# A change to a kernel

A Trainium2 kernel in raw Bass. Each change is traced through the code before it is run; then its result is given, and at the end why.

## The inputs

From the reference program:

~~~python
D_MODEL = 1024
BATCH = 1
SEQ = 1024
DEPTH = 1
DEC_BATCH = 1
DEC_SEQ = 64
PAST_LEN = 512
CHUNK = 64
EPS = 1e-6
BRANCH_W = D_MODEL // 2
GLA_HEADS = 4
GLA_DK = BRANCH_W // 8
GLA_DV = BRANCH_W // GLA_HEADS
GLA_LOWRANK = 16
GLA_TAU = 16.0
GDN_HEADS = 4
GDN_DK = BRANCH_W // GDN_HEADS
GDN_DV = BRANCH_W // GDN_HEADS
CONV_W = 4
S5_WIDTH = BRANCH_W
S5_GROUP = 16
S5_GROUPS = S5_WIDTH // S5_GROUP
S5_STATE = 64
GLA_QK = GLA_HEADS * GLA_DK
GLA_V = GLA_HEADS * GLA_DV
GDN_QK = GDN_HEADS * GDN_DK
GDN_V = GDN_HEADS * GDN_DV
GDN_CONV_CH = 2 * GDN_QK + GDN_V
IN_SIZES = (GLA_QK, GLA_QK, GLA_V, GLA_V, GLA_LOWRANK, GDN_CONV_CH, GDN_HEADS, GDN_HEADS, GDN_V, S5_WIDTH)
D_IN = 2 * GLA_QK + 2 * GLA_V + GLA_LOWRANK + GDN_CONV_CH + 2 * GDN_HEADS + GDN_V + S5_WIDTH
MOE_GROUPS = 4
EXPERTS_PER_GROUP = 4
N_EXPERTS = MOE_GROUPS * EXPERTS_PER_GROUP
TOP_K = 2
D_FF_EXPERT = D_MODEL // 4
kernel_name = 'hybrid_gla_gdn_s5_hmoe_streaming_step'
~~~

The reference program's inputs, by name, type and shape:

~~~text
x_prompt: float32 [1, 1024, 1024]
x_sample: float32 [1, 64, 1024]
c_prompt: float32 [1, 1024]
c_sample: float32 [1, 1024]
state_gla: float32 [1, 1, 4, 64, 128]
state_gdn: float32 [1, 1, 4, 128, 128]
cache_gdn_conv: float32 [1, 1, 3, 1536]
state_s5_re: float32 [1, 1, 32, 64]
state_s5_im: float32 [1, 1, 32, 64]
norm1_w: float32 [1, 1024]
norm2_w: float32 [1, 1024]
final_norm_w: float32 [1024]
w_ada: float32 [1, 1024, 6144]
b_ada: float32 [1, 6144]
w_in: float32 [1, 1024, 4120]
w_alpha_up: float32 [1, 16, 256]
b_alpha: float32 [1, 256]
gla_norm_w: float32 [1, 128]
conv_w: float32 [1, 4, 1536]
gdn_a_log: float32 [1, 4]
gdn_dt_bias: float32 [1, 4]
gdn_norm_w: float32 [1, 128]
s5_a_re: float32 [1, 32, 64]
s5_a_im: float32 [1, 32, 64]
s5_log_dt: float32 [1, 32]
s5_b_re: float32 [1, 32, 64, 16]
s5_b_im: float32 [1, 32, 64, 16]
s5_c_re: float32 [1, 32, 16, 64]
s5_c_im: float32 [1, 32, 16, 64]
s5_d: float32 [1, 512]
w_glu: float32 [1, 512, 512]
b_glu: float32 [1, 512]
w_br_a: float32 [1, 512, 1024]
w_br_b: float32 [1, 512, 1024]
w_br_c: float32 [1, 512, 1024]
w_gate: float32 [1, 1024, 3072]
b_gate: float32 [1, 3072]
w_out: float32 [1, 1024, 1024]
w_route_group: float32 [1, 1024, 4]
b_route_group: float32 [1, 4]
w_route_expert: float32 [1, 1024, 16]
b_route_expert: float32 [1, 16]
w_exp_gate: float32 [1, 16, 1024, 256]
w_exp_up: float32 [1, 16, 1024, 256]
w_exp_down: float32 [1, 16, 256, 1024]
~~~

## The kernel

This version passes the check below. Parts that the changes do not touch are left out, as marked.

~~~python
from contextlib import ExitStack
import numpy as np
import concourse.bass as bass
import concourse.mybir as mybir
F32 = mybir.dt.float32
I32 = mybir.dt.int32
U32 = mybir.dt.uint32
ALU = mybir.AluOpType
ACT = mybir.ActivationFunctionType
AX = mybir.AxisListType
P = 128
D = 1024
KD = D // P
SEQ = 1024
DEC = 64
TOK = SEQ + DEC
NT = 9
TP = NT * P
# ... lines 19 to 21 left out
KB = BR // P
HEADS = 4
GDK = 64
DV = 128
LOWR = 16
TAU = 16.0
CONVCH = 3 * BR
NCV = CONVCH // P
CW = 4
# ... lines 31 to 40 left out
FF = D // 4
MT = 32
COL = dict(qa=0, ka=256, va=512, ga=1024, aa=1536, qkv=1552, beta=3088, a=3092, gb=3096, u=3608)
PIECES = [(0, 364), (364, 364), (728, 360)]
# ... lines 45 to 51 left out
def stage_start(nc, g, d):
    with ExitStack() as ctx:
        def sb(name, shape, dt=F32):
            return ctx.enter_context(nc.sbuf_tensor(name, shape, dt))
        def sem(name):
            return (g.kept if name in SOFTWARE_DMA else ctx).enter_context(nc.semaphore(name))
# ... lines 58 to 65 left out
        ada_w = sb("ada_w", [P, 3, KD, 512])
        mod_rows = sb("mod_rows", [2, 6 * D])
# ... lines 68 to 73 stand in the diff
        norm_loaded = sem("norm_loaded")
        ada_loaded = [sem(f"ada_loaded{b}") for b in range(3)]
        masks_done = sem("masks_done")
        pad_zero = sem("pad_zero")
        ssq_done = sem("ssq_done")
        std_done = sem("std_done")
        rstd_done = sem("rstd_done")
        hat_done = sem("hat_done")
        turned = sem("turned")
        h_raw = sem("h_raw")
        silu_done = sem("silu_done")
# ... lines 85 to 89 left out
        scale_done = sem("scale_done")
# ... lines 91 to 97 left out
        def _(sp):
            sp.dma_start(c_cols[:, :, 0], d["c_prompt"][0].rearrange("(k p) -> p k", p=P),
                         allow_slow_non_contiguous=True).then_inc(c_loaded, 16)
            sp.dma_start(c_cols[:, :, 1], d["c_sample"][0].rearrange("(k p) -> p k", p=P),
                         allow_slow_non_contiguous=True).then_inc(c_loaded, 16)
# ... lines 103 to 114 left out
        def _(pool):
# ... lines 116 to 124 left out
            for t, op, step, cm in ((g.ident, ALU.is_equal, 1, -1), (g.upto, ALU.is_ge, 1, -1), (g.after, ALU.is_gt, -1, 1)):
                pool.wait_ge(masks_done, n)
                nc.gpsimd.affine_select(out=t[:], in_=t[:], compare_op=op, fill=0.0, base=0,
                                        pattern=[[step, P]], channel_multiplier=cm).then_inc(masks_done, 1)
# ... lines 129 to 236 left out
        def sb(name, shape, dt=F32):
            return ctx.enter_context(nc.sbuf_tensor(name, shape, dt))
        def sem(name):
            return ctx.enter_context(nc.semaphore(name))
# ... lines 241 to 267 left out
        loaded = sem("s5_loaded")
        b_loaded = sem("s5_b_loaded")
        c_loaded = sem("s5_c_loaded")
        step = sem("s5_step")
# ... lines 272 to 490 left out
        def sb(name, shape, dt=F32):
            return ctx.enter_context(nc.sbuf_tensor(name, shape, dt))
        def sem(name):
            return ctx.enter_context(nc.semaphore(name))
# ... lines 495 to 499 left out
        before = before_space[:].rearrange("p (n r a) -> p n r a", r=2, a=PAIRS)
# ... lines 501 to 507 left out
        v_done = sem("s5_v_done")
# ... lines 509 to 512 left out
        gate_done = sem("s5_gate_done")
# ... lines 514 to 517 left out
        stored = sem("s5_stored")
        ps = [ctx.enter_context(nc.psum_tensor(f"s5_ps{b}", [P, 512], F32)) for b in range(8)]
# ... lines 520 to 660 left out
def stage_glu(nc, g, d):
    with ExitStack() as ctx:
        def sb(name, shape):
            return ctx.enter_context(nc.sbuf_tensor("glu_" + name, shape, F32))
        w = sb("w", [P, KB, BR])
        w_br = sb("w_br", [P, KB, D])
        bias = sb("bias", [P, KB])
        gate = sb("gate", [P, KB, PW])
        loaded, br_loaded, psum, gate_done, done, br_psum, mixed = (ctx.enter_context(nc.semaphore(f"glu_{n}")) for n in (
            "loaded", "br_loaded", "psum", "gate_done", "done", "br_psum", "mixed"))
        ps = [ctx.enter_context(nc.psum_tensor(f"glu_ps{b}", [P, 512], F32)) for b in range(8)]
# ... lines 672 to 741 left out
        bias = ctx.enter_context(nc.sbuf_tensor(f"{name}_b_gate", [P, KD], F32))
        gate = [ctx.enter_context(nc.sbuf_tensor(f"{name}_gate{b}", [P, PW], F32)) for b in range(3)]
        def sem(what):
            return ctx.enter_context(nc.semaphore(f"{name}_{what}"))
# ... lines 746 to 749 left out
        gate_done = sem("gate_done")
        gated = sem("gated")
# ... lines 752 to 757 left out
        def cols(j, base=0):
# ... lines 759 to 820 left out
        def sb(name, shape, dt=F32):
            return ctx.enter_context(nc.sbuf_tensor(name, shape, dt))
        def sem(name):
            return ctx.enter_context(nc.semaphore("gla_" + name))
# ... lines 825 to 843 left out
        state = [sb(f"gla_state{b}", [P, 2, DV]) for b in range(2)]
        state_mid = resets[:, 0:4 * DV].rearrange("p (c a v) -> p c a v", c=2, a=2)
        o_sq = sb("gla_o_sq", [P, DV])
        ssq = sb("gla_ssq", [P, NT * HEADS])
        std = sb("gla_std", [P, NT * HEADS])
        in_loaded = [sem(f"in_loaded{b}") for b in range(7)]
        in_psum, in_done = sem("in_psum"), sem("in_done")
        loaded, pads, pre_psum, pre_done, soft, rel_done, exp_done, q_done, k_done, factors_done = (sem(n) for n in (
            "loaded pads pre_psum pre_done soft rel_done exp_done q_done k_done factors_done").split())
        k_turned, k_rows_done, att_psum, att_done, ds_psum, mid_done, scaled, state_done = (sem(n) for n in (
            "k_turned k_rows_done att_psum att_done ds_psum mid_done scaled state_done").split())
        o_psum, o_done, ssq_done, std_done, rstd_done, gated, o_turned, branch_done, stored, step = (sem(n) for n in (
            "o_psum o_done ssq_done std_done rstd_done gated o_turned branch_done stored step").split())
        ps = [ctx.enter_context(nc.psum_tensor(f"gla_ps{b}", [P, 512], F32)) for b in range(8)]
# ... lines 858 to 860 left out
        w_in = rows_view(d["w_in"][0])
# ... lines 862 to 1102 left out
def stage_gdn_in(nc, g, d, out):
    with ExitStack() as ctx:
        def sb(name, shape, dt=F32):
            return ctx.enter_context(nc.sbuf_tensor("cv_" + name, shape, dt))
        def sem(name):
            return ctx.enter_context(nc.semaphore("cv_" + name))
        S0 = SEQ + 2 * (CW - 1)
# ... lines 1110 to 1146 stand in the diff
                sp.dma_start(taps[:, :, t], d["conv_w"][0, t].rearrange("(k p) -> p k", p=P), allow_slow_non_contiguous=True).then_inc(loaded, 16)
# ... lines 1148 to 1158 stand in the diff
                    sp.dma_start(out["conv"][who][0, 0, t].rearrange("(k p) -> p k", p=P), tails[:, :, who, t],
                                 allow_slow_non_contiguous=True).then_inc(stored, 16)
# ... lines 1161 to 1172 stand in the diff
                    pool.wait_ge(tails_done, j - 1)
# ... lines 1174 to 1179 stand in the diff
                nc.gpsimd.tensor_copy(tails[:, j, 0], src)
                nc.gpsimd.tensor_copy(tails[:, j, 1], raw[:, j % 2, RAW - CW + 1:RAW]).then_inc(tails_done, 1)
        @block.tensor
        def _(pe):
            def turn_v(j):
                pe.wait_ge(silu_done, 2 * (j + 1))
                if j == V0:
# ... lines 1187 to 1198 stand in the diff
                    if j:
                        pe.wait_ge(raw_done, 4 * (j - 1) + n + (2 if n == 2 else 1))
# ... lines 1201 to 1226 stand in the diff
                act.wait_ge(conv, CW * (j + 1))
                dst = g.gdn_qk[:, j] if j < V0 else v_cols[:, j % 2]
                if j >= V0 + 2:
# ... lines 1230 to 1235 stand in the diff
                    act.wait_ge(tails_done, j - 1)
                for n, (at, width) in enumerate(PIECES):
                    act.wait_ge(psum, 3 * j + n + 1)
# ... lines 1239 to 1264 stand in the diff
                nc.vector.tensor_scalar(a, raw[:, j % 2, 0:RUN], taps[:, j, 0:1], None, ALU.mult).then_inc(conv, 1)
# ... lines 1266 to 1283 stand in the diff
            return ctx.enter_context(nc.sbuf_tensor("gd_" + name, list(shape), F32))
# ... lines 1285 to 1298 stand in the diff
        att = [sb(f"att{b}") for b in range(2)]
# ... lines 1300 to 1307 left out
        xt = [sb(f"xt{b}") for b in range(2)]
# ... lines 1309 to 1319 stand in the diff
        S = {n: sem(n) for n in names}
        ps = [ctx.enter_context(nc.psum_tensor(f"gd_ps{b}", [P, HEADS, P], F32)) for b in range(8)]
        block = ctx.enter_context(nc.Block())
        q_all, k_all = g.gdn_qk[:, 0:HEADS], g.gdn_qk[:, HEADS:2 * HEADS]
        def heads(mask):
            return mask.unsqueeze(1).broadcast_to([P, HEADS, P])
        def per_head(cols, n=P):
            return cols.unsqueeze(2).broadcast_to([n, HEADS, P])
# ... lines 1328 to 1331 left out
        def rows(c):
# ... lines 1333 to 1340 stand in the diff
                    sp.wait_ge(S["gate_psum"], NT * (c - 1))
                sp.dma_start(w_gate[:, c % 2], gate_view[:, :, P * c:P * c + P]).then_inc(S[f"gate_w{c % 2}"], 16)
            sp.wait_ge(S["state"], 16)
            sp.dma_start(out["gdn"][0][0, 0].rearrange("h k v -> k h v"), state[0][:]).then_inc(S["stored"], 16)
            sp.wait_ge(S["stored"], 16)
            sp.dma_start(state[0][:], d["state_gdn"][0, 0].rearrange("h k v -> k h v")).then_inc(S["state_in"], 16)
            sp.wait_ge(S["state"], 17)
            sp.dma_start(out["gdn"][1][0, 0].rearrange("h k v -> k h v"), state[1][:]).then_inc(S["stored"], 16)
# ... lines 1349 to 1376 stand in the diff
                nc.gpsimd.tensor_tensor(steps[:], heads(g.after[:]), per_head(log_g[:, i]), ALU.mult).then_inc(S["steps"], 1)
                pool.wait_ge(S["dec_exp"], 2 * i + 1)
                nc.gpsimd.tensor_tensor(decay_t[:], decay_t[:], heads(g.upto[:]), ALU.mult).then_inc(S["dec_mask"], 1)
                pool.wait_ge(S["dec_exp"], 2 * i + 2)
                nc.gpsimd.tensor_tensor(decay[:], decay[:], heads(g.after[:]), ALU.mult).then_inc(S["dec_mask"], 1)
                pool.wait_ge(S["a"], i + 1)
                nc.gpsimd.tensor_tensor(x[1][:], a_mat[:], heads(blocks[:, 0]), ALU.mult).then_inc(S["d"], 1)
                pool.wait_ge(S["d"], i + 1)
# ... lines 1385 to 1399 stand in the diff
            for i in range(NT):
# ... lines 1401 to 1415 left out
                for q in range(PER_TILE):
                    c, t = JOBS[PER_TILE * i + q]
                    last = nc.scalar.activation(g.gate_rows(t)[:, P * c:P * c + P], ps[7][:, q], ACT.Copy)
                last.then_inc(S["gate_out"], 1)
                for name, bank in (("p16", 1), ("p32", 0), ("p64", 3)):
                    act.wait_ge(S[name + "_psum"], i + 1)
# ... lines 1422 to 1443 stand in the diff
                if i:
                    dve.wait_ge(S["wk_psum"], i)
                nc.vector.tensor_tensor(k_in[:], ps[0][:], per_head(beta_grow[:, i]), ALU.mult).then_inc(S["k_in"], 1)
                nc.vector.tensor_tensor(k_out[b][:], ps[0][:], per_head(grow[:, 1, i]), ALU.mult).then_inc(S["k_out"], 1)
# ... lines 1448 to 1523 left out
        def _(pe):
            def product(bank, lhs, rhs, done, rowsl=slice(0, P), start=True):
                for h in range(HEADS):
                    last = nc.tensor.matmul(ps[bank][rowsl, h], lhs(h), rhs(h), start=start and h == 0, stop=h == HEADS - 1,
                                            skip_group_check=True)
# ... lines 1529 to 1532 left out
            def gate(i, q):
# ... lines 1534 to 1537 left out
                if i >= 2 and q == 0:
                    pe.wait_ge(S["state"], 2 * (i - 1))
                for k in range(KD):
# ... lines 1541 to 1547 stand in the diff
                                        start=q == 0, stop=q == 3, skip_group_check=True)
            last.then_inc(S["pre_psum"], 1)
            pe.wait_ge(S["grow_done"], 1)
# ... lines 1551 to 1616 left out
            def solve(i, c):
# ... lines 1618 to 1622 left out
                if c == 0:
                    pe.wait_ge(S["v_in"], i + 1)
                    if i:
                        pe.wait_ge(S["u_out"], 2 * i)
                    product(4, of(solve_t[b]), of(v_in[b]), None)
# ... lines 1628 to 1635 stand in the diff
                if i:
# ... lines 1637 to 1661 left out
def stage_gdn_out(nc, g, d):
    with ExitStack() as ctx:
        def sb(name, shape):
            return ctx.enter_context(nc.sbuf_tensor("go_" + name, shape, F32))
# ... lines 1666 to 1677 stand in the diff
        def _(sp):
            sp.dma_start(norm_col[:], d["gdn_norm_w"][0].rearrange("(p o) -> p o", o=1), allow_slow_non_contiguous=True).then_inc(loaded, 16)
        @block.tensor
        def _(pe):
            for i in range(NT):
                n = P if i < NT - 1 else DEC
                pe.wait_ge(gated, i + 1)
                if i == 0:
                    pe.wait_ge(gate_done, NT)
                if i >= 4:
                    pe.wait_ge(done, i - 3)
                for h in range(HEADS):
                    last = nc.tensor.transpose(ps[4 + i % 4][:, P * h:P * h + n], g.gdn_v[0:n, i, DV * h:DV * h + DV], g.ident[0:n, 0:n])
# ... lines 1691 to 1709 stand in the diff
                act.wait_ge(turned, i + 1)
                nc.scalar.activation(g.branch[:, :, P * i:P * i + n], ps[4 + i % 4][:].rearrange("p (h t) -> p h t", h=HEADS)[:, :, 0:n],
# ... lines 1712 to 1721 stand in the diff
                for h in range(HEADS):
                    o = g.gdn_v[0:n, i, DV * h:DV * h + DV]
                    last = nc.vector.scalar_tensor_tensor(o, o, std[0:n, HEADS * i + h:HEADS * i + h + 1], gate[0:n, i, DV * h:DV * h + DV],
                                                          ALU.mult, ALU.mult)
                last.then_inc(gated, 1)
# ... lines 1727 to 1730 left out
def stage_project(nc, g, d):
    with ExitStack() as ctx:
        def sb(name, shape):
            return ctx.enter_context(nc.sbuf_tensor("pj_" + name, shape, F32))
        def sem(name):
            return (g.kept if name in SOFTWARE_DMA else ctx).enter_context(nc.semaphore("pj_" + name))
# ... lines 1737 to 1744 left out
        square = sb("square", [P, D])
        ssq = sb("ssq", [P, NT])
        std = sb("std", [P, NT])
        rstd = sb("rstd", [P, NT])
        logits = sb("logits", [NL, 2, P])
        S = {n: sem(n) for n in ("w_loaded x_loaded rows_loaded route_loaded pads scale added ssq std rstd scaled h2 stored0 stored1 stored2 "
                                 "proj_psum gated turned h2t logit_psum logit_out logit_turned").split()}
        stored = [S["stored0"], S["stored1"], S["stored2"]]
        ps = [ctx.enter_context(nc.psum_tensor(f"pj_ps{b}", [P, 512], F32)) for b in range(8)]
# ... lines 1754 to 1814 left out
                nc.vector.scalar_tensor_tensor(rows[:, 1, who], rows[:, 1, who], 1.0, norm_row[:], ALU.add, ALU.mult).then_inc(S["scale"], 1)
# ... lines 1816 to 1826 left out
                    nc.vector.tensor_tensor(branch_sum[0:n, i % 2, half], ps[2 * (i % 2) + c][0:n], rows[0:n, 0, who, half], ALU.mult).then_inc(S["gated"], 1)
# ... lines 1828 to 1839 left out
                nc.vector.scalar_tensor_tensor(h2[:, i % 3], x1[:, i], rstd[:, i:i + 1], rows[:, 1, who], ALU.mult, ALU.mult).then_inc(S["scaled"], 1)
# ... lines 1841 to 1868 left out
        def sb(name, shape, dt=F32):
            return ctx.enter_context(nc.sbuf_tensor("rt_" + name, shape, dt))
        def sem(name):
            return (g.kept if name in SOFTWARE_DMA else ctx).enter_context(nc.semaphore("rt_" + name))
        before = sb("before", [P, P])
# ... lines 1874 to 1885 left out
        top = sb("top", [P, 2, NT])
# ... lines 1887 to 1897 left out
        S = {n: sem(n) for n in "step made zero_stored exp_done psum scattered slot_rows turned".split()}
        ps = [ctx.enter_context(nc.psum_tensor(f"rt_ps{b}", [P, 512], F32)) for b in range(3)]
# ... lines 1900 to 1939 left out
            nc.tensor.transpose(ps[2][:, 0:MT], slot_rows[:], g.ident[0:MT, 0:MT]).then_inc(S["turned"], 1)
# ... lines 1941 to 2009 left out
        def sb(name, shape):
            return ctx.enter_context(nc.sbuf_tensor("ex_" + name, shape, F32))
        def sem(name):
            return (g.kept if name in SOFTWARE_DMA else ctx).enter_context(nc.semaphore("ex_" + name))
        w_in = sb("w_in", [P, 2, 2, KD, FF])
# ... lines 2015 to 2020 left out
        S = {n: sem(n) for n in "in_loaded0 in_loaded1 down_loaded0 down_loaded1 x_loaded0 x_loaded1 turned xt_out gu_psum silu hid down_psum y_out stored0 stored1".split()}
        pair = lambda name: (S[name + "0"], S[name + "1"])
        in_loaded, down_loaded, x_loaded, stored = pair("in_loaded"), pair("down_loaded"), pair("x_loaded"), pair("stored")
        ps = [ctx.enter_context(nc.psum_tensor(f"ex_ps{b}", [P, 512], F32)) for b in range(8)]
# ... lines 2025 to 2180 left out
        def sb(name, shape):
            return ctx.enter_context(nc.sbuf_tensor("co_" + name, shape, F32))
        def sem(name):
            return (g.kept if name in SOFTWARE_DMA else ctx).enter_context(nc.semaphore("co_" + name))
        rows = sb("rows", [P, 3, 2, D])
        weights = sb("weights", [P, 2, 2, P])
        gated = sb("gated", [P, 2, D])
        gain = sb("gain", [P, 2, D])
        final_w = sb("final_w", [P, D])
        square = sb("square", [P, D])
        ssq = sb("ssq", [P, NT])
        std = sb("std", [P, NT])
        rstd = sb("rstd", [P, NT])
        S = {n: sem(n) for n in "gathered0 gathered1 gathered2 gains_loaded weights psum gated added ssq std rstd y stored".split()}
        gathered = [S[f"gathered{b}"] for b in range(3)]
        ps = [ctx.enter_context(nc.psum_tensor(f"co_ps{b}", [P, 512], F32)) for b in range(4)]
# ... lines 2197 to 2275 left out
                    nc.vector.tensor_tensor(gated[0:n, i % 2, half], ps[2 * (i % 2) + c][0:n], gain[0:n, who, half], ALU.mult).then_inc(S["gated"], 1)
# ... lines 2277 to 2290 left out
def build(nc, d, out):
    g = Shared()
    out = dict(y=out[0:2], gla=(out[2], out[7]), gdn=(out[3], out[8]), conv=(out[4], out[9]), s5=(out[5:7], out[10:12]))
    with ExitStack() as ctx:
        g.kept = ctx.enter_context(ExitStack())
        def sb(name, shape, stack=ctx):
            return stack.enter_context(nc.sbuf_tensor(name, shape, F32))
        g.mod_dram = nc.dram_tensor("mod_dram", [2, 6 * D], F32, kind="Internal").ap()
        g.ident = sb("ident", [P, P])
        g.upto = sb("upto", [P, P])
        g.after = sb("after", [P, P])
# ... lines 2302 to 2308 stand in the diff
        g.token_dram = nc.dram_tensor("token_dram", [XS, 1], F32, kind="Internal").ap()
        stage_start(nc, g, d)
        g.mix = sb("mix", [P, KD, TOK])
# ... lines 2312 to 2322 left out
        with ExitStack() as inner:
# ... lines 2324 to 2326 left out
            g.gla_gate = sb("gla_gate", [P, NT, BR], inner)
            stage_gla(nc, g, d, out)
        stage_merge(nc, g, d, "a", 0, False)
        reuse_semaphores(nc)
# ... lines 2331 to 2337 stand in the diff
            stage_gdn_in(nc, g, d, out)
# ... lines 2339 to 2345 left out
        def sb(name, shape, dt=F32):
            return ctx.enter_context(nc.sbuf_tensor(name, shape, dt))
# ... lines 2348 to 2373 left out
~~~

## The check

Each version is built for the chip and then run in the instruction-level simulator with its race detector on. The run must end, and the outputs must be finite and agree with the reference within bounds. A version can fail by a data race, a semaphore race, a deadlock, NaN or inf, wrong values, a read of memory that it has not written, or a refusal by the build. The simulator fills memory that was never written with NaN and refuses most reads of bytes that still belong to an earlier tile. The race detector takes semaphore waits and drains, with what follows from them, as order. Queue order serves between TensorE's matmuls and transposes, except in the row-tile case below; on another engine it does not order a compute instruction's write after an earlier compute instruction's read, whatever the distance. It also counts as data races, when nothing orders them, two engines on one PSUM bank and 32-partition quadrant, reads included; two matmuls from different row tiles of one tiling mode into one bank and quadrant; and two Pool instructions in which different Q7 cores both read or both write the same 16 partitions, the cores being counted from each operand's start partition. A wait on an engine's compute instruction covers its earlier compute instructions. Most reads of SBUF or PSUM bytes last written under another tensor's name are refused, padding included.

## Change 1, to the kernel above

~~~diff
--- before.py
+++ after.py
@@ -68,6 +68,7 @@
         bias_rows = sb("bias_rows", [2, 6 * D])
         norm_cols = sb("norm_cols", [P, 2, KD])
         norm_scale = sb("norm_scale", [P, KD, 2])
+        g.mod_cols = sb("mod_cols", [P, 48, 2])
         x_loaded = sem("x_loaded")
         c_loaded = sem("c_loaded")
         bias_loaded = sem("bias_loaded")
@@ -1110,37 +1111,36 @@
         RAW = S0 + DEC
         RUN = RAW - (CW - 1)
         w = sb("w", [P, 2, KD, P])
-        w_ba = sb("w_ba", [P, KD, 2 * HEADS])
+        NARROW = 4 * HEADS
+        TRIO = 96
+        w_ba = sb("w_ba", [P, KD, 32])
+        pick = sb("pick", [P, 2 * HEADS, 32])
+        fold = sb("fold", [TRIO, NARROW])
+        narrow_cols = sb("narrow_cols", [TRIO, TP])
         raw = sb("raw", [P, 2, RAW])
         acc = sb("acc", [P, 2, RUN])
         v_cols = sb("v_cols", [P, 2, TP])
+        squares = sb("squares", [P, 3, TOK])
         taps = sb("taps", [P, NCV, CW])
         history = sb("history", [P, NCV, CW - 1])
         tails = sb("tails", [P, NCV, 2, CW - 1])
-        ba_cols = sb("ba_cols", [2 * HEADS, TP])
-        squares = v_cols
-        inv = acc
+        narrow = sb("narrow", [P, NT, NARROW])
+        unit = sb("unit", [P, NT, 2 * HEADS])
+        soft = sb("soft", [P, NT, HEADS])
+        rate = sb("rate", [P, HEADS])
+        dt_bias = sb("dt_bias", [P, HEADS])
         loaded, ba_loaded, psum, raw_done, pads, edges, conv, silu_done, v_turned, v_done = (sem(n) for n in (
             "loaded ba_loaded psum raw_done pads edges conv silu_done v_turned v_done").split())
         w_loaded = [sem(f"w_loaded{b}") for b in range(2)]
-        ba_psum, ba_out, ba_turned, ba_done, sq_done, sq_psum, root_done, inv_done, unit_done, stored, tails_done = (sem(n) for n in (
-            "ba_psum ba_out ba_turned ba_done sq_done sq_psum root_done inv_done unit_done stored tails_done").split())
+        rate_loaded, masks, folds, sq_done, sq_psum, narrow_psum, narrow_out, narrow_turned, narrow_done = (sem(n) for n in (
+            "rate_loaded masks folds sq_done sq_psum narrow_psum narrow_out narrow_turned narrow_done").split())
+        root_done, unit_done, rate_done, beta_done, step, soft_done, scale_done, stored, tails_done = (sem(n) for n in (
+            "root_done unit_done rate_done beta_done step soft_done scale_done stored tails_done").split())
         ps = [ctx.enter_context(nc.psum_tensor(f"cv_ps{b}", [P, 512], F32)) for b in range(8)]
+        narrow_ps = ps[5:8]
         block = ctx.enter_context(nc.Block())
         w_in = rows_view(d["w_in"][0])
         V0 = 2 * HEADS
-        def root(act, j):
-            for n, (at, width) in enumerate(PIECES):
-                act.wait_ge(sq_psum, 3 * j + n + 1)
-                if j >= 2:
-                    act.wait_ge(unit_done, j - 1)
-                nc.scalar.activation(inv[:, j % 2, at:at + width], ps[n][:, 0:width], ACT.Sqrt, bias=g.eps[:]).then_inc(root_done, 1)
-        def out_v(dve, j):
-            for q in range(3):
-                dve.wait_ge(v_turned, 3 * (j - V0) + q + 1)
-                h = j - V0
-                nc.vector.tensor_copy(g.gdn_v[:, 3 * q:3 * q + 3, DV * h:DV * h + DV],
-                                      ps[3 + q][:, 0:3 * P].rearrange("p (i v) -> p i v", i=3)).then_inc(v_done, 1)
         @block.sync
         def _(sp):
             for t in range(CW):
@@ -1148,11 +1148,15 @@
             for t in range(CW - 1):
                 sp.dma_start(history[:, :, t], d["cache_gdn_conv"][0, 0, t].rearrange("(k p) -> p k", p=P),
                              allow_slow_non_contiguous=True).then_inc(loaded, 16)
-            sp.dma_start(w_ba[:], w_in[:, :, COL["beta"]:COL["beta"] + 2 * HEADS]).then_inc(ba_loaded, 16)
             for j in range(NCV):
                 if j >= 2:
                     sp.wait_ge(psum, 3 * (j - 1))
                 sp.dma_start(w[:, j % 2], w_in[:, :, COL["qkv"] + P * j:COL["qkv"] + P * j + P]).then_inc(w_loaded[j % 2], 16)
+                if j == 1:
+                    sp.wait_ge(pads, 1)
+                    sp.dma_start(w_ba[:, :, 2 * HEADS:NARROW], w_in[:, :, COL["beta"]:COL["beta"] + 2 * HEADS]).then_inc(ba_loaded, 16)
+                    sp.dma_start(rate[:], d["gdn_a_log"].broadcast_to([P, HEADS]), allow_slow_non_contiguous=True).then_inc(rate_loaded, 16)
+                    sp.dma_start(dt_bias[:], d["gdn_dt_bias"].broadcast_to([P, HEADS]), allow_slow_non_contiguous=True).then_inc(rate_loaded, 16)
             sp.wait_ge(tails_done, NCV)
             for who in range(2):
                 for t in range(CW - 1):
@@ -1161,12 +1165,37 @@
             sp.wait_ge(stored, 16 * 2 * (CW - 1))
         @block.gpsimd
         def _(pool):
-            for n, t in enumerate((v_cols[:, :, TOK:TP], g.gdn_qk[:, :, TOK:TP], ba_cols[:, TOK:TP], raw[:, :, 0:CW - 1])):
+            n = 0
+            for t in (w_ba[:], raw[:, :, 0:CW - 1], v_cols[:, :, TOK:TP], g.gdn_qk[:, :, TOK:TP], narrow_cols[:, TOK:TP], pick[:]):
                 if n:
                     pool.wait_ge(pads, n)
                 nc.gpsimd.memset(t, 0.0).then_inc(pads, 1)
-            pool.wait_ge(pads, 4)
+                n += 1
+            pool.wait_ge(pads, n)
+            for j in range(2 * HEADS):
+                nc.gpsimd.memset(pick[:, j, j:j + 1], 1.0).then_inc(pads, 1)
+                n += 1
+                pool.wait_ge(pads, n)
             pool.wait_ge(loaded, 16 * (2 * CW - 1))
+            def mask(m):
+                blocks = g.gdn_blocks
+                if m == 0:
+                    nc.gpsimd.memset(blocks[:], 1.0).then_inc(masks, 1)
+                elif m <= 4:
+                    size = 4 << m
+                    view = blocks[:, m - 1].rearrange("p (a b) -> p a b", b=size)
+                    for q, (base, step_, cm) in enumerate(((0, -size, 1), (size - 1, size, -1))):
+                        pool.wait_ge(masks, 2 * m - 1 + q)
+                        nc.gpsimd.affine_select(out=view, in_=view, compare_op=ALU.is_ge, fill=0.0, base=base,
+                                                pattern=[[step_, P // size], [0, size]], channel_multiplier=cm).then_inc(masks, 1)
+                elif m <= 7:
+                    q = 8 - m
+                    pool.wait_ge(masks, 4 + m)
+                    nc.gpsimd.tensor_tensor(blocks[:, q], blocks[:, q], blocks[:, q - 1], ALU.subtract).then_inc(masks, 1)
+                elif m == 8:
+                    nc.gpsimd.memset(g.gdn_state[:], 0.0)
+                elif m == 9:
+                    nc.gpsimd.memset(g.gdn_ssq[:], 1.0)
             for j in range(NCV):
                 if j >= 2:
                     pool.wait_ge(conv, CW * (j - 1))
@@ -1174,6 +1203,7 @@
                 if j:
                     pool.wait_ge(edges, j)
                 nc.gpsimd.tensor_copy(raw[:, j % 2, SEQ + CW - 1:S0], history[:, j]).then_inc(edges, 1)
+                mask(j)
                 pool.wait_ge(raw_done, 4 * (j + 1))
                 src = raw[:, j % 2, SEQ:SEQ + CW - 1]
                 pool.wait_ge(edges, j + 1)
@@ -1187,12 +1217,37 @@
                     pe.wait_ge(pads, 4)
                 for q in range(3):
                     n = 3 * (j - V0) + q
-                    if n >= 3:
-                        pe.wait_ge(v_done, n - 2)
+                    if n >= 2:
+                        pe.wait_ge(v_done, n - 1)
                     for a in range(3):
                         i = 3 * q + a
-                        last = nc.tensor.transpose(ps[3 + q][:, P * a:P * a + P], v_cols[:, j % 2, P * i:P * i + P], g.ident[:])
+                        last = nc.tensor.transpose(ps[3 + n % 2][:, P * a:P * a + P], v_cols[:, j % 2, P * i:P * i + P], g.ident[:])
                     last.then_inc(v_turned, 1)
+            def lengths(heads):
+                pe.wait_ge(sq_done, heads[-1] + 1)
+                if heads[0] == 0:
+                    pe.wait_ge(pads, 6 + 2 * HEADS)
+                for n, (at, width) in enumerate(PIECES):
+                    for a, j in enumerate(heads):
+                        last = nc.tensor.matmul(narrow_ps[n][32 * a:32 * a + 32, 0:width], pick[:, j], squares[:, j % 3, at:at + width],
+                                                start=j < 3, stop=False, skip_group_check=True)
+                last.then_inc(sq_psum, 1)
+            def rates():
+                pe.wait_ge(ba_loaded, 16)
+                for n, (at, width) in enumerate(PIECES):
+                    for k in range(KD):
+                        a = k % 3
+                        last = nc.tensor.matmul(narrow_ps[n][32 * a:32 * a + 32, 0:width], w_ba[:, k], g.h[:, k, at:at + width],
+                                                start=False, stop=k >= KD - 3, skip_group_check=True)
+                    last.then_inc(narrow_psum, 1)
+            def turn_narrow():
+                pe.wait_ge(narrow_out, 3)
+                pe.wait_ge(folds, 2)
+                pe.wait_ge(v_done, 3 * (NCV - 2 - V0))
+                for i in range(NT):
+                    last = nc.tensor.matmul(ps[4][:, NARROW * i:NARROW * i + NARROW], narrow_cols[:, P * i:P * i + P], fold[:],
+                                            start=i == 0, stop=i == NT - 1, skip_group_check=True)
+                last.then_inc(narrow_turned, 1)
             for j in range(NCV):
                 pe.wait_ge(w_loaded[j % 2], 16 * (j // 2 + 1))
                 for n, (at, width) in enumerate(PIECES):
@@ -1201,26 +1256,20 @@
                     for k in range(KD):
                         last = nc.tensor.matmul(ps[n][:, 0:width], w[:, j % 2, k], g.h[:, k, at:at + width], start=k == 0, stop=k == KD - 1)
                     last.then_inc(psum, 1)
+                if j == 4:
+                    lengths((0, 1, 2))
+                if j == 7:
+                    lengths((3, 4, 5))
+                if j == 9:
+                    lengths((6, 7))
+                    rates()
+                if j == NCV - 1:
+                    turn_narrow()
                 if j > V0:
+                    if j == NCV - 1:
+                        pe.wait_ge(narrow_done, 1)
                     turn_v(j - 1)
-            pe.wait_ge(ba_loaded, 16)
-            for n, (at, width) in enumerate(PIECES):
-                pe.wait_ge(raw_done, 4 * (NCV - 1) + n + (2 if n == 2 else 1))
-                for k in range(KD):
-                    last = nc.tensor.matmul(ps[n][0:2 * HEADS, 0:width], w_ba[:, k], g.h[:, k, at:at + width], start=k == 0, stop=k == KD - 1)
-                last.then_inc(ba_psum, 1)
             turn_v(NCV - 1)
-            pe.wait_ge(ba_out, 3)
-            for i in range(NT):
-                last = nc.tensor.transpose(ps[7][:, 2 * HEADS * i:2 * HEADS * i + 2 * HEADS], ba_cols[:, P * i:P * i + P],
-                                           g.ident[0:2 * HEADS, 0:2 * HEADS])
-            last.then_inc(ba_turned, 1)
-            for j in range(V0):
-                pe.wait_ge(sq_done, j + 1)
-                for n, (at, width) in enumerate(PIECES):
-                    if j:
-                        pe.wait_ge(root_done, 3 * (j - 1) + n + 1)
-                    nc.tensor.matmul(ps[n][:, 0:width], g.ones[:], squares[:, j % 2, at:at + width], start=True, stop=True).then_inc(sq_psum, 1)
         @block.scalar
         def _(act):
             def silu(j):
@@ -1230,6 +1279,11 @@
                     act.wait_ge(v_turned, 3 * (j - 1 - V0))
                 nc.scalar.activation(dst[:, 0:SEQ], acc[:, j % 2, 0:SEQ], ACT.Silu).then_inc(silu_done, 1)
                 nc.scalar.activation(dst[:, SEQ:TOK], acc[:, j % 2, SEQ + CW - 1:RUN], ACT.Silu).then_inc(silu_done, 1)
+                if j < V0:
+                    act.wait_ge(silu_done, 2 * (j + 1))
+                    if j >= 3:
+                        act.wait_ge(sq_psum, j // 3)
+                    nc.scalar.activation(squares[:, j % 3], dst[:, 0:TOK], ACT.Square).then_inc(sq_done, 1)
             for j in range(NCV):
                 if j >= 2:
                     act.wait_ge(conv, CW * (j - 1))
@@ -1239,26 +1293,40 @@
                     end = min(at + width, SEQ)
                     nc.scalar.activation(raw[:, j % 2, CW - 1 + at:CW - 1 + end], ps[n][:, 0:end - at], ACT.Copy).then_inc(raw_done, 1)
                 nc.scalar.activation(raw[:, j % 2, S0:RAW], ps[2][:, width - DEC:width], ACT.Copy).then_inc(raw_done, 1)
+                if j == 10:
+                    for n, (at, width) in enumerate(PIECES):
+                        act.wait_ge(narrow_psum, n + 1)
+                        nc.scalar.activation(narrow_cols[:, at:at + width], narrow_ps[n][0:TRIO, 0:width], ACT.Copy).then_inc(narrow_out, 1)
                 if j:
                     silu(j - 1)
             silu(NCV - 1)
-            for n, (at, width) in enumerate(PIECES):
-                act.wait_ge(ba_psum, n + 1)
-                nc.scalar.activation(ba_cols[:, at:at + width], ps[n][0:2 * HEADS, 0:width], ACT.Copy).then_inc(ba_out, 1)
-            act.wait_ge(v_turned, 12)
-            for j in range(V0):
-                if j >= 2:
-                    act.wait_ge(sq_psum, 3 * (j - 1))
-                nc.scalar.activation(squares[:, j % 2, 0:TOK], g.gdn_qk[:, j, 0:TOK], ACT.Square).then_inc(sq_done, 1)
-                if j >= 1:
-                    root(act, j - 1)
-            root(act, V0 - 1)
+            act.wait_ge(rate_loaded, 32)
+            act.wait_ge(narrow_done, 1)
+            nc.scalar.activation(unit[:], narrow[:, :, 0:2 * HEADS], ACT.Sqrt, bias=g.eps[:]).then_inc(root_done, 1)
+            nc.scalar.activation(g.gdn_beta[:], narrow[:, :, 2 * HEADS:3 * HEADS], ACT.Sigmoid).then_inc(beta_done, 1)
+            nc.scalar.activation(rate[:], rate[:], ACT.Exp).then_inc(rate_done, 1)
+            act.wait_ge(step, 1)
+            nc.scalar.activation(soft[:], g.gdn_log_g[:], ACT.Abs).then_inc(soft_done, 1)
+            act.wait_ge(soft_done, 1)
+            nc.scalar.activation(soft[:], soft[:], ACT.Exp, scale=-1.0).then_inc(soft_done, 1)
+            act.wait_ge(soft_done, 2)
+            nc.scalar.activation(soft[:], soft[:], ACT.Ln, bias=1.0).then_inc(soft_done, 1)
         @block.vector
         def _(dve):
+            def out_v(j):
+                for q in range(3):
+                    n = 3 * (j - V0) + q
+                    dve.wait_ge(v_turned, n + 1)
+                    h = j - V0
+                    nc.vector.tensor_copy(g.gdn_v[:, 3 * q:3 * q + 3, DV * h:DV * h + DV],
+                                          ps[3 + n % 2][:, 0:3 * P].rearrange("p (i v) -> p i v", i=3)).then_inc(v_done, 1)
+            nc.vector.tensor_tensor(fold[:], g.ident[0:TRIO, 0:NARROW], g.ident[0:TRIO, 32:32 + NARROW], ALU.add).then_inc(folds, 1)
+            dve.wait_ge(folds, 1)
+            nc.vector.tensor_tensor(fold[:], fold[:], g.ident[0:TRIO, 64:64 + NARROW], ALU.add).then_inc(folds, 1)
             for j in range(NCV):
                 dve.wait_ge(raw_done, 4 * (j + 1))
                 dve.wait_ge(edges, j + 1)
-                dve.wait_ge(pads, 4)
+                dve.wait_ge(pads, 2)
                 if j >= 2:
                     dve.wait_ge(silu_done, 2 * (j - 1))
                 a = acc[:, j % 2]
@@ -1266,18 +1334,30 @@
                 for t in range(1, CW):
                     dve.wait_ge(conv, CW * j + t)
                     nc.vector.scalar_tensor_tensor(a, raw[:, j % 2, t:t + RUN], taps[:, j, t:t + 1], a, ALU.mult, ALU.add).then_inc(conv, 1)
+                if j == NCV - 1:
+                    dve.wait_ge(narrow_turned, 1)
+                    nc.vector.tensor_copy(narrow[:], ps[4][:, 0:NT * NARROW].rearrange("p (i c) -> p i c", i=NT)).then_inc(narrow_done, 1)
                 if j > V0:
-                    out_v(dve, j - 1)
-            out_v(dve, NCV - 1)
-            dve.wait_ge(ba_turned, 1)
-            nc.vector.tensor_copy(g.gdn_ba[:], ps[7][:, 0:NT * 2 * HEADS].rearrange("p (i c) -> p i c", i=NT)).then_inc(ba_done, 1)
-            for j in range(V0):
-                dve.wait_ge(root_done, 3 * (j + 1))
-                r = inv[:, j % 2, 0:TOK]
-                nc.vector.reciprocal(r, r).then_inc(inv_done, 1)
-                dve.wait_ge(inv_done, j + 1)
-                x = g.gdn_qk[:, j, 0:TOK]
-                nc.vector.scalar_tensor_tensor(x, x, DV ** -0.5 if j < HEADS else 1.0, r, ALU.mult, ALU.mult).then_inc(unit_done, 1)
+                    out_v(j - 1)
+            out_v(NCV - 1)
+            dve.wait_ge(narrow_done, 1)
+            dve.wait_ge(rate_loaded, 32)
+            nc.vector.tensor_tensor(g.gdn_log_g[:], narrow[:, :, 3 * HEADS:], dt_bias[:].unsqueeze(1).broadcast_to([P, NT, HEADS]),
+                                    ALU.add).then_inc(step, 1)
+            dve.wait_ge(root_done, 1)
+            nc.vector.reciprocal(unit[:], unit[:]).then_inc(unit_done, 1)
+            dve.wait_ge(unit_done, 1)
+            dve.wait_ge(beta_done, 1)
+            nc.vector.tensor_scalar(g.gdn_q_unit[:], unit[:, :, 0:HEADS], DV ** -0.5, None, ALU.mult)
+            nc.vector.tensor_tensor(g.gdn_v_scale[:], g.gdn_beta[:], unit[:, :, HEADS:], ALU.mult).then_inc(scale_done, 1)
+            dve.wait_ge(scale_done, 1)
+            nc.vector.tensor_tensor(g.gdn_beta[:], g.gdn_v_scale[:], unit[:, :, HEADS:], ALU.mult)
+            dve.wait_ge(soft_done, 3)
+            nc.vector.scalar_tensor_tensor(g.gdn_log_g[:], g.gdn_log_g[:], 0.0, soft[:], ALU.max, ALU.add).then_inc(step, 1)
+            dve.wait_ge(step, 2)
+            dve.wait_ge(rate_done, 1)
+            nc.vector.scalar_tensor_tensor(g.gdn_log_g[:], g.gdn_log_g[:], -1.0, rate[:].unsqueeze(1).broadcast_to([P, NT, HEADS]),
+                                           ALU.mult, ALU.mult)
 def stage_gdn(nc, g, d, out):
     with ExitStack() as ctx:
         def sb(name, shape=(P, HEADS, P)):
@@ -1285,14 +1365,10 @@
         def sem(name):
             return ctx.enter_context(nc.semaphore("gd_" + name))
         NG_ = NT * HEADS
-        blocks = sb("blocks", [P, 4, P])
-        rate = sb("rate", [P, HEADS])
-        dt_bias = sb("dt_bias", [P, HEADS])
-        beta = sb("beta", [P, NT, HEADS])
-        log_g = sb("log_g", [P, NT, HEADS])
+        blocks, beta, v_scale, log_g = g.gdn_blocks, g.gdn_beta, g.gdn_v_scale, g.gdn_log_g
         grow = sb("grow", [P, 4, NT, HEADS])
         beta_grow = sb("beta_grow", [P, NT, HEADS])
-        soft = beta_grow
+        square = ctx.enter_context(nc.sbuf_tensor("gd_square", [P, P], mybir.dt.bfloat16))
         k_in = sb("k_in")
         k_out = [sb(f"k_out{b}") for b in range(2)]
         v_in = [sb(f"v_in{b}") for b in range(2)]
@@ -1309,11 +1385,11 @@
         between = [sb(f"between{b}") for b in range(3)]
         u = sb("u")
         q_state = x[1]
-        state = [sb(f"state{b}") for b in range(2)]
+        state = [g.gdn_state, sb("state1")]
         w_gate = sb("w_gate", [P, 2, KD, P])
         JOBS = [(c, t) for c in range(BR // P) for t in range(NT)]
         PER_TILE = len(JOBS) // NT
-        names = ("loaded masks rate_done sig_done soft_done step g_done pre_psum grow_done bg_done "
+        names = ("pre_psum grow_done bg_done ssq "
                  "kt_psum k_in k_out v_in steps dec_psum dec_exp dec_mask kk_psum qk_psum a att at_psum dt between d x1 x1t "
                  "p2_psum p2 p4_psum p4 x2_psum x2 x3_psum x3 p16_psum p16 x4_psum x4 p32_psum p32 x5_psum x5 p64_psum p64 x6_psum x6 "
                  "gate_w0 gate_w1 gate_psum gate_out wk_psum wk u_psum qs_psum u_out ds_psum state o_psum qs_out o_out stored state_in").split()
@@ -1333,8 +1409,6 @@
             return slice(CHUNK * c, CHUNK * c + CHUNK)
         @block.sync
         def _(sp):
-            sp.dma_start(rate[:], d["gdn_a_log"].broadcast_to([P, HEADS]), allow_slow_non_contiguous=True).then_inc(S["loaded"], 16)
-            sp.dma_start(dt_bias[:], d["gdn_dt_bias"].broadcast_to([P, HEADS]), allow_slow_non_contiguous=True).then_inc(S["loaded"], 16)
             gate_view = rows_view(d["w_in"][0])[:, :, COL["gb"]:COL["gb"] + BR]
             for c in range(BR // P):
                 if c >= 2:
@@ -1349,28 +1423,11 @@
             sp.wait_ge(S["stored"], 32)
         @block.gpsimd
         def _(pool):
-            n = 0
-            def done(ins):
-                nonlocal n
-                ins.then_inc(S["masks"], 1)
-                n += 1
-                pool.wait_ge(S["masks"], n)
-            done(nc.gpsimd.memset(blocks[:], 1.0))
-            for m in range(4):
-                size = 8 << m
-                view = blocks[:, m].rearrange("p (a b) -> p a b", b=size)
-                for base, step, cm in ((0, -size, 1), (size - 1, size, -1)):
-                    done(nc.gpsimd.affine_select(out=view, in_=view, compare_op=ALU.is_ge, fill=0.0, base=base,
-                                                 pattern=[[step, P // size], [0, size]], channel_multiplier=cm))
-            for m in (3, 2, 1):
-                done(nc.gpsimd.tensor_tensor(blocks[:, m], blocks[:, m], blocks[:, m - 1], ALU.subtract))
-            done(nc.gpsimd.memset(state[0][:], 0.0))
-            pool.wait_ge(S["g_done"], 1)
             for i in range(NT):
                 b = i % 2
                 if i >= 2:
                     pool.wait_ge(S["u_psum"], 2 * (i - 1))
-                nc.gpsimd.tensor_tensor(v_in[b][:], g.gdn_v[:, i].rearrange("p (h v) -> p h v", h=HEADS), per_head(beta[:, i]),
+                nc.gpsimd.tensor_tensor(v_in[b][:], g.gdn_v[:, i].rearrange("p (h v) -> p h v", h=HEADS), per_head(v_scale[:, i]),
                                         ALU.mult).then_inc(S["v_in"], 1)
                 if i:
                     pool.wait_ge(S["x3_psum"], 2 * i)
@@ -1385,15 +1442,15 @@
                 nc.gpsimd.tensor_tensor(x[0][:], heads(g.ident[:]), x[1][:], ALU.subtract).then_inc(S["x1"], 1)
         @block.scalar
         def _(act):
-            act.wait_ge(S["loaded"], 32)
-            nc.scalar.activation(rate[:], rate[:], ACT.Exp).then_inc(S["rate_done"], 1)
-            nc.scalar.activation(beta[:], g.gdn_ba[:, :, 0:HEADS], ACT.Sigmoid).then_inc(S["sig_done"], 1)
-            act.wait_ge(S["step"], 1)
-            nc.scalar.activation(soft[:], log_g[:], ACT.Abs).then_inc(S["soft_done"], 1)
-            act.wait_ge(S["soft_done"], 1)
-            nc.scalar.activation(soft[:], soft[:], ACT.Exp, scale=-1.0).then_inc(S["soft_done"], 1)
-            act.wait_ge(S["soft_done"], 2)
-            nc.scalar.activation(soft[:], soft[:], ACT.Ln, bias=1.0).then_inc(S["soft_done"], 1)
+            def squares(i):
+                n = P if i < NT - 1 else DEC
+                act.wait_ge(S["o_out"], i + 1)
+                for h in range(HEADS):
+                    q = HEADS * i + h
+                    if q:
+                        act.wait_ge(S["ssq"], q)
+                    nc.scalar.activation(square[0:n], g.gdn_v[0:n, i, DV * h:DV * h + DV], ACT.Square,
+                                         accum_out=g.gdn_ssq[0:n, q:q + 1]).then_inc(S["ssq"], 1)
             act.wait_ge(S["pre_psum"], 1)
             nc.scalar.activation(grow[:].rearrange("p a i h -> p (a i h)"), ps[0][:].rearrange("p h t -> p (h t)")[:, 0:4 * NG_],
                                  ACT.Exp).then_inc(S["grow_done"], 1)
@@ -1422,22 +1479,14 @@
                     nc.scalar.activation(joint[:], ps[bank][:], ACT.Copy).then_inc(S[name], 1)
                 act.wait_ge(S["wk_psum"], i + 1)
                 nc.scalar.activation(wk[b][:], ps[1][:], ACT.Copy, scale=-1.0).then_inc(S["wk"], 1)
+                if i:
+                    squares(i - 1)
+            squares(NT - 1)
         @block.vector
         def _(dve):
-            dve.wait_ge(S["loaded"], 32)
-            nc.vector.tensor_tensor(log_g[:], g.gdn_ba[:, :, HEADS:], dt_bias[:].unsqueeze(1).broadcast_to([P, NT, HEADS]),
-                                    ALU.add).then_inc(S["step"], 1)
-            dve.wait_ge(S["soft_done"], 3)
-            nc.vector.scalar_tensor_tensor(log_g[:], log_g[:], 0.0, soft[:], ALU.max, ALU.add).then_inc(S["step"], 1)
-            dve.wait_ge(S["step"], 2)
-            dve.wait_ge(S["rate_done"], 1)
-            nc.vector.scalar_tensor_tensor(log_g[:], log_g[:], -1.0, rate[:].unsqueeze(1).broadcast_to([P, NT, HEADS]),
-                                           ALU.mult, ALU.mult).then_inc(S["g_done"], 1)
             dve.wait_ge(S["grow_done"], 1)
-            dve.wait_ge(S["sig_done"], 1)
             nc.vector.tensor_tensor(beta_grow[:], beta[:], grow[:, 0], ALU.mult).then_inc(S["bg_done"], 1)
             dve.wait_ge(S["bg_done"], 1)
-            dve.wait_ge(S["masks"], 13)
             def prepare(i):
                 b = i % 2
                 dve.wait_ge(S["kt_psum"], i + 1)
@@ -1541,7 +1590,6 @@
                     last = nc.tensor.matmul(ps[7][:, q], g.h[:, k, P * t:P * t + P], w_gate[:, c % 2, k], start=q == 0 and k == 0,
                                             stop=q == PER_TILE - 1 and k == KD - 1, skip_group_check=True)
                 last.then_inc(S["gate_psum"], 1)
-            pe.wait_ge(S["g_done"], 1)
             flat_g = log_g[:].rearrange("p i h -> p (i h)")
             for q, m in enumerate((g.upto[:], g.after[:], g.row_sel[:, 0:P], g.row_sel[:, P:2 * P])):
                 last = nc.tensor.matmul(ps[0][:].rearrange("p h t -> p (h t)")[:, NG_ * q:NG_ * q + NG_], m, flat_g,
@@ -1628,8 +1676,6 @@
                     pe.wait_ge(S["wk"], i + 1)
                 if n:
                     pe.wait_ge(S["state"], n)
-                if n == 0:
-                    pe.wait_ge(S["masks"], 13)
                 if n == 16:
                     pe.wait_ge(S["state_in"], 16)
                 product(4, lambda h: wk[b][:, h, rows(c)], of(s), "u_psum", rows(c), start=False)
@@ -1666,12 +1712,12 @@
         def sem(name):
             return ctx.enter_context(nc.semaphore("go_" + name))
         gate = sb("gate", [P, NT, BR])
-        square = sb("square", [P, DV])
-        ssq = sb("ssq", [P, NT * HEADS])
+        ssq = g.gdn_ssq
+        q_unit = g.gdn_q_unit[:].rearrange("p i h -> p (i h)")
         std = sb("std", [P, NT * HEADS])
         norm_col = sb("norm_col", [P, 1])
-        loaded, gate_done, ssq_done, std_done, rstd_done, gated, turned, done, pads = (sem(n) for n in (
-            "loaded gate_done ssq_done std_done rstd_done gated turned done pads").split())
+        loaded, gate_done, scaled, std_done, rstd_done, gated, turned, done = (sem(n) for n in (
+            "loaded gate_done scaled std_done rstd_done gated turned done").split())
         ps = [ctx.enter_context(nc.psum_tensor(f"go_ps{b}", [P, 512], F32)) for b in range(8)]
         block = ctx.enter_context(nc.Block())
         @block.sync
@@ -1691,19 +1737,10 @@
                 last.then_inc(turned, 1)
         @block.scalar
         def _(act):
+            act.wait_ge(scaled, 2)
+            nc.scalar.activation(std[:], ssq[:], ACT.Sqrt, scale=1.0 / DV, bias=g.eps[:]).then_inc(std_done, 1)
             for i in range(NT):
                 nc.scalar.activation(gate[:, i], g.gate_rows(i), ACT.Silu).then_inc(gate_done, 1)
-            for i in range(NT):
-                n = P if i < NT - 1 else DEC
-                for h in range(HEADS):
-                    q = HEADS * i + h
-                    if q:
-                        act.wait_ge(ssq_done, q)
-                    nc.scalar.activation(square[0:n], g.gdn_v[0:n, i, DV * h:DV * h + DV], ACT.Square,
-                                         accum_out=ssq[0:n, q:q + 1]).then_inc(ssq_done, 1)
-            act.wait_ge(ssq_done, NT * HEADS)
-            act.wait_ge(pads, 1)
-            nc.scalar.activation(std[:], ssq[:], ACT.Sqrt, scale=1.0 / DV, bias=g.eps[:]).then_inc(std_done, 1)
             act.wait_ge(loaded, 16)
             for i in range(NT):
                 n = P if i < NT - 1 else DEC
@@ -1712,10 +1749,14 @@
                                      ACT.Copy, scale=norm_col[:, 0:1]).then_inc(done, 1)
         @block.vector
         def _(dve):
-            nc.vector.memset(ssq[DEC:P, HEADS * (NT - 1):], 1.0).then_inc(pads, 1)
+            nc.vector.tensor_tensor(ssq[:], ssq[:], q_unit, ALU.mult).then_inc(scaled, 1)
+            dve.wait_ge(scaled, 1)
+            nc.vector.tensor_tensor(ssq[:], ssq[:], q_unit, ALU.mult).then_inc(scaled, 1)
             dve.wait_ge(std_done, 1)
             nc.vector.reciprocal(std[:], std[:]).then_inc(rstd_done, 1)
             dve.wait_ge(rstd_done, 1)
+            nc.vector.tensor_tensor(std[:], std[:], q_unit, ALU.mult).then_inc(rstd_done, 1)
+            dve.wait_ge(rstd_done, 2)
             for i in range(NT):
                 n = P if i < NT - 1 else DEC
                 dve.wait_ge(gate_done, i + 1)
@@ -2302,7 +2343,6 @@
         g.ones = sb("ones", [P, P])
         g.row_sel = sb("row_sel", [P, 2 * P])
         g.eps = sb("eps", [P, 1])
-        g.mod_cols = sb("mod_cols", [P, 48, 2])
         g.h = sb("h", [P, KD, TP])
         g.h2_dram = nc.dram_tensor("h2_dram", [TOK, D], F32, kind="Internal").ap()
         g.ys_dram = nc.dram_tensor("ys_dram", [XS, D], F32, kind="Internal").ap()
@@ -2331,7 +2371,13 @@
         with ExitStack() as inner:
             g.gdn_qk = sb("gdn_qk", [P, 2 * HEADS, TP], inner)
             g.gdn_v = sb("gdn_v", [P, NT, BR], inner)
-            g.gdn_ba = sb("gdn_ba", [P, NT, 2 * HEADS], inner)
+            g.gdn_blocks = sb("gdn_blocks", [P, 4, P], inner)
+            g.gdn_state = sb("gdn_state0", [P, HEADS, P], inner)
+            g.gdn_beta = sb("gdn_beta", [P, NT, HEADS], inner)
+            g.gdn_v_scale = sb("gdn_v_scale", [P, NT, HEADS], inner)
+            g.gdn_log_g = sb("gdn_log_g", [P, NT, HEADS], inner)
+            g.gdn_q_unit = sb("gdn_q_unit", [P, NT, HEADS], inner)
+            g.gdn_ssq = sb("gdn_ssq", [P, NT * HEADS], inner)
             gate_p = g.branch[:].rearrange("p k t -> p (k t)")[:, 0:8 * BR].rearrange("p (i c) -> p i c", i=8)
             gate_s = sb("gdn_gate_s", [P, BR], inner)
             g.gate_rows = lambda i: gate_p[:, i] if i < 8 else gate_s[:]
~~~

### Trace

1. The hunks in order.
 - stage_start: `g.mod_cols` is now allocated in the stage's stack; a later hunk deletes it from `build`.
 - stage_gdn_in, declarations: `w_ba` widens to 32 columns. `pick`, `fold`, `narrow_cols` [96, TP], `squares` (3 buffers), `narrow`, `unit`, `soft`, `rate` and `dt_bias` are new. `narrow_ps = ps[5:8]`. Semaphores are renamed.
 - sync: the `w_ba` load moves after `pads` 1; rate loads are added.
 - Pool: six pads, eight ones in `pick`, and `mask(j)` in the loop.
 - PE: `turn_v` uses banks 3 and 4; `lengths`, `rates` and `turn_narrow` are new.
 - ACT: squares in `silu`, three narrow copies, a gate tail.
 - DVE: `fold`, the `narrow` copy, a scale tail.
 - stage_gdn: tensors come from `g`; setup goes; squares of the output are added on ACT.
 - stage_gdn_out: `ssq` and `std` are scaled by `q_unit`.
 - build: seven tensors replace `gdn_ba`.

2. Is `g.mod_cols` read after stage_start frees it? No printed later line names it. stage_project and the combine stage use row tiles and PSUM; `g.mod_dram` remains for the modulation. The left-out lines cannot settle it, so no finding rests there.

3. Space. Across build plus stage_gdn, old: 288 + 2048 + 32 + 288 + 2048 = 4704. New: 2048 + 2048 + 4·144 + 144 + 256 = 5072. Growth is 368 bytes, against 48·2·4 = 384 released by `mod_cols`, so stage_gdn does not grow.
 stage_gdn_in holds 8192 + 1024 + 1024 + 64 + 4608 + 8752 + 8728 + 9216 + 13056 + 192 + 144 + 288 + 576 + 288 + 144 + 32 = 56328. The inner tensors are 36864 + 18432 + 4096 + 720 + 2048 = 62160. Outer: 3076 + 36864 + 34816, plus a branch of about 17408, is 92164. The sum is 210652 against about 212800, if the left-out lines keep nothing more and `branch` has TOK columns. It fits on what is printed.

4. Pads. Pool waits for each pad before the next, so value 1 means `w_ba`, 2 means `raw`, 3 means `v_cols`, 4 means `gdn_qk`, 5 means `narrow_cols`, 6 means `pick`; the ones take it to 14. Sync waits 1 before loading columns 8 to 15 of `w_ba`. DVE now waits 2, which is the `raw` pad. PE waits `6 + 2 * HEADS` = 14 before using `pick`, and that also covers the pad of `narrow_cols`. Each threshold matches its writer.

5. Masks. m=0 brings `masks` to 1. m=1 waits 1 and 2 and ends at 3; m=4 waits 7 and 8 and ends at 9. m=5 waits `4 + m` = 9 and subtracts block 2 from block 3; m=6 waits 10, m=7 waits 11. Sizes `4 << m` are 8, 16, 32, 64 as before, and subtraction runs downward through 3, 2, 1. m=8 and m=9 zero the state and set `gdn_ssq` to 1, with later Pool increments behind them. Do the next stage's reads need the removed waits? The old `gdn_ba` copy incremented `ba_done`, which nothing awaited, yet stage_gdn read it; the end of the block is therefore what orders the stages.

6. Accumulation in banks 5 to 7. `lengths((0, 1, 2))` writes 32 rows at 0, 32 and 64 with `start=j < 3`, once per quadrant in each bank. Could the start at rows 32 clear the bits of rows 0? The Trainium skill's PSUM page gives the zero region as the bank times the quadrants written, so it does not. Heads 3 to 7 and the eight `rates` products use start False and add. `pick[:, j]` puts head j's sum in row j and zero elsewhere; `w_ba` is zero outside columns 8 to 15. All three quadrants are written over every piece's width. K is 128 throughout, so no row tiles differ; column tiles have disjoint partitions.

7. `squares` buffers. ACT waits its own Silu (`silu_done` 2(j+1)), then for j=3 waits `sq_psum` 1, for j=6 waits 2. PE waits `sq_done` 3, 6 and 8. Is this a cycle? PE at j=4 has already issued group 4; it needs squares 0 to 2, the last in ACT trip 3. ACT trip 4 copies `raw` 4 first, then `silu(3)` needs `sq_psum` 1, which PE supplies without trip 4. At j=7 the need is square 5 from ACT trip 6, at j=9 square 7 from trip 8. ACT always runs on what PE has already been able to issue. The cycle is absent.

8. Narrow output. ACT trip 10 waits `narrow_psum` n+1 for each bank; PE does not touch banks 5 to 7 after that bank's last product. It fills 96 rows, columns 0 to 1087, with the pad covering the rest. `turn_narrow` at j=11 waits `narrow_out` 3, `folds` 2 and `v_done` 3·(12−2−8) = 6. Transposes n=0 to 5 have therefore left bank 4. Nine products of 16 columns fill 144; the first clears the bank's bits and the others overwrite clear columns. `fold` has ones at p = c, 32+c and 64+c, so the three partial rows are summed. DVE waits `narrow_turned`, copies, and PE waits `narrow_done` before transpose n=7 can reuse bank 4.

9. Two transpose banks. n=2 waits `v_done` 1, n=3 waits 2, n=8 waits 7: each is the copy of n−2. DVE trip 11 waits `narrow_turned` before `out_v(10)`; PE needs only `v_done` 6, from DVE trip 10. No wait meets itself.

10. Tail on ACT and DVE. `rate_loaded` 32 covers both loads. `step` 1 precedes Abs; `soft_done` 1, 2, 3 separate the in-place passes; `step` 2 separates the last `log_g` pass. `unit` is rooted, awaited, inverted and awaited. `gdn_beta` is overwritten only after `scale_done`, whose instruction read it. Pad tokens give a root of 1e-3, hence a beta of about 5e5, but their k and v are zero and the values finite.

11. Algebra. With raw k and u scaled by r, u = βr·v − βr²·Σ(k·k)u. `v_scale` is βr, the new `beta` is βr², and the state update k·u is unchanged. The output lacks only the query factor. stage_gdn_out multiplies `ssq` by `q_unit` twice before the root, which keeps eps exact, and the reciprocal once. `scaled` 2 and `rstd_done` 2 match.

12. Squares in stage_gdn. `squares(i-1)` waits `o_out` i and runs after `wk` of tile i. The increment of `o_out` is left out, as is the DVE order around it; the two-slot `wk` and `k_out` fit a pipeline one tile deep. The bf16 `square` is scrap: the ScalarE tables page says the accumulator adds fp32 results, and `accum_out` is fp32. Each pass waits for the last through `ssq`. Rows 64 to 127 of the last tile hold the 1.0 written earlier, so the root is finite.

13. Weighing. No fault appears in the printed lines. The riskiest new access is the reuse of bank 4 for `narrow`; `pe.wait_ge(v_done, 3 * (NCV - 2 - V0))` closes its entry and `pe.wait_ge(narrow_done, 1)` its exit. What remains open is the unseen part of stage_gdn around `o_out`, unseen readers of `mod_cols`, and a space margin of about 2 KiB. The forecast is that it passes.

Verdict before the run: it passes the check (chance of passing: 82 in 100).

### Result

The version passed the check. It also gave the right result on a Trainium2 chip.

## Why change 1 passed

A near version was refused by the build:

~~~text
AssertionError: ran out of SBUF while allocating tensor gd_w_gate (dt.float32[128, 2, 8, 128]); need 8192B, have 7616B (base=221728, top=229344)
  line 2418, in kernel: build(nc, d, out)
  line 2386, in build: stage_gdn(nc, g, d, out)
  line 1389, in stage_gdn: w_gate = sb("w_gate", [P, 2, KD, P])
  line 1364, in sb: return ctx.enter_context(nc.sbuf_tensor("gd_" + name, list(shape), F32))
~~~

From that version to this one:

~~~diff
--- before.py
+++ after.py
@@ -69,4 +69,5 @@
         norm_cols = sb("norm_cols", [P, 2, KD])
         norm_scale = sb("norm_scale", [P, KD, 2])
+        g.mod_cols = sb("mod_cols", [P, 48, 2])
         x_loaded = sem("x_loaded")
         c_loaded = sem("c_loaded")
@@ -1179,5 +1180,4 @@
             def mask(m):
                 blocks = g.gdn_blocks
-                made = 4 * m
                 if m == 0:
                     nc.gpsimd.memset(blocks[:], 1.0).then_inc(masks, 1)
@@ -1369,5 +1369,5 @@
         grow = sb("grow", [P, 4, NT, HEADS])
         beta_grow = sb("beta_grow", [P, NT, HEADS])
-        square = sb("square", [P, P])
+        square = ctx.enter_context(nc.sbuf_tensor("gd_square", [P, P], mybir.dt.bfloat16))
         k_in = sb("k_in")
         k_out = [sb(f"k_out{b}") for b in range(2)]
@@ -2344,5 +2344,4 @@
         g.row_sel = sb("row_sel", [P, 2 * P])
         g.eps = sb("eps", [P, 1])
-        g.mod_cols = sb("mod_cols", [P, 48, 2])
         g.h = sb("h", [P, KD, TP])
         g.h2_dram = nc.dram_tensor("h2_dram", [TOK, D], F32, kind="Internal").ap()
~~~

The place that decided it is SBUF in stage_gdn. The near version stopped at `gd_w_gate`: it needed 8192 B and had 7616 B, 576 B short. Two edits differ from it in space. `g.mod_cols = sb("mod_cols", [P, 48, 2])` moved from `build` into stage_start's stack, which gives back 48·2·4 = 384 B per partition by the time stage_gdn runs. `gd_square` went from fp32 (512 B) to `mybir.dt.bfloat16` (256 B), saving 256 B. Together that is 640 B, so `w_gate` fits with about 64 B over; neither edit alone covers 576 B. `w_gate` is the last SBUF tensor printed in that stage.

The rule, that a tensor must fit between base and top, comes from the message. The bf16 buffer loses nothing: only `accum_out` into the fp32 `g.gdn_ssq` is used, and the Trainium skill's page on ScalarE activation tables says the accumulator adds fp32 results. The early release is sound as far as the run shows: no read of `mod_cols` was refused and the values were right, though possible readers after stage_start are left out.

The new orders also hold: `pe.wait_ge(v_done, 3 * (NCV - 2 - V0))` waits for 6 before bank 4 is reused, and `pe.wait_ge(narrow_done, 1)` guards it afterwards.

The trace in hindsight. The forecast was right. Step 3 decided it: 4704 to 5072 B is growth of 368 B against 384 B released, so by that count, which leaves out any padding of small tensors, stage_gdn ends 16 B smaller than in the kernel before the change. Its stage_gdn_in sum of 210652 B also recounts.

Step 13 is false in "a space margin of about 2 KiB": that is stage_gdn_in's estimate, while stage_gdn, where the near version stopped, has about 64 B left (7616 + 640 − 8192).

Steps 2 and 12 rested on left-out lines (readers of `mod_cols`, the increment of `o_out`), and step 3 assumed the width of `branch`. The pass settles the first two for the simulator; the chip run shows only a right result.

To carry over. When a change moves a stage's tensors into a longer-lived scope, compare bytes at the fullest stage, counting what is released as well as added, and check that a tensor released early has no later reader.
